# A change to a kernel

A Trainium2 kernel in Tile. Each change is traced through the code before it is run; then its result is given, and at the end why.

## The inputs

From the reference program:

~~~python
D_MODEL = 1024
BATCH = 1
SEQ = 512
DEPTH = 4
CHUNK = 64
QBLOCK = 128
ROPE_THETA = 10000.0
EPS = 1e-6
N_MIXERS = 3
N_A = (DEPTH + 2) // 3
N_B = (DEPTH + 1) // 3
N_C = DEPTH // 3
A_WIDTH = D_MODEL
CONV_WIDTH = 3
B_HEADS = 16
B_HEAD_DIM = 64
B_WIDTH = B_HEADS * B_HEAD_DIM
IDX_HEADS = 8
IDX_DIM = 64
IDX_ROPE_DIM = 32
TOPK_MAX = 256
B_IN_COLS = 4 * B_WIDTH + IDX_HEADS * IDX_DIM + IDX_DIM + IDX_HEADS
C_HEADS = 16
C_Q_LORA = 384
C_KV_LORA = 256
C_NOPE = 64
C_ROPE = 32
C_V = 64
C_QK = C_NOPE + C_ROPE
C_WIDTH = C_HEADS * C_V
C_IN_COLS = C_Q_LORA + C_KV_LORA + C_ROPE + C_WIDTH
DEPTH_2 = 1
CTX_LEN = 256
GRID_W = 64
NA_HEADS = 8
HEAD_DIM = 64
NA_WIDTH = NA_HEADS * HEAD_DIM
NA_WIN_ROWS = 8
NA_WIN_COLS = 16
GM_GROUPS = 8
GM_CHUNK = 128
GM_WIDTH = D_MODEL // 2
GM_GROUP_DIM = GM_WIDTH // GM_GROUPS
PEER_HEADS = 8
PEER_N_KEYS = 128
PEER_EXPERTS = PEER_N_KEYS * PEER_N_KEYS
PEER_TOPK = 16
PEER_QDIM = 256
PEER_HALF = PEER_QDIM // 2
PEER_BLOCK = 128
def setup_inputs(seed=0):
    out = dict(first_inputs(seed))
    for name, value in second_inputs(seed + 1).items():
        if name != "x":
            out[name + "_2"] = value
    return out
def setup_inputs(seed=0):
    import zlib
    import numpy as np
    out = dict(_drawn_inputs(seed))
    spreads = {}
    factors = {'a_conv_b': 2.838,
     'b_norm': 4.298,
     'b_q_norm': 8.0,
     'b_k_norm': 8.0,
     'c_norm': 8.0,
     'c_q_lat_norm': 8.0,
     'c_kv_lat_norm': 8.0,
     'c_q_norm': 8.0,
     'c_k_norm': 8.0,
     'ctx_2': 8.0,
     'c_ctx_2': 5.755,
     'ada_b_2': 4.896,
     'norm1_g_2': 28.963,
     'norm2_g_2': 200.0,
     'na_rpb_2': 200.0,
     'gm_ln_g_2': 200.0,
     'gm_bs_2': 64.0,
     'w_proj_a_2': 3.868,
     'final_g_2': 180.287,
     'peer_u_2': 2.773}
    for name, (base, spread) in spreads.items():
        noise = np.random.default_rng([zlib.crc32(name.encode()), seed]).standard_normal(out[name].shape)
        drawn = base * np.exp(spread * noise) if base else spread * noise
        out[name] = __import__('jax').numpy.asarray(drawn.astype(out[name].dtype))
    for name, factor in factors.items():
        out[name] = (out[name] * factor).astype(out[name].dtype)
    return out
~~~

## The kernel

This version passes the check below. Parts that the changes do not touch are left out, as marked.

~~~python
import itertools
import numpy as np
from contextlib import ExitStack, contextmanager
import concourse.bacc as bacc
import concourse.bass as bass
import concourse.tile as tile
from concourse import bass_utils, mybir
from concourse._compat import with_exitstack
F32 = mybir.dt.float32
F32R = mybir.dt.float32r
I32 = mybir.dt.int32
U32 = mybir.dt.uint32
AF = mybir.ActivationFunctionType
OP = mybir.AluOpType
AX = mybir.AxisListType
PSUM = bass.MemoryType.PSUM
D = 1024
KD = 8
S = 512
NT = 4
EPS = 1e-6
BIG = 1e30
AHEAD = 21
MORE = 12
EARLY = 4
CLOCK = (0.9, 2.5, 1.2)
SGB = 10
TD = 3
ND = TD * 128
BY_ACT = (2, 6)
S_AT = (1, 5)
CAND = [(a, 16 // (a + 1)) for a in range(8)]
class Stream:
    def __init__(self, nc, pools, units, ahead_load, ahead_split):
        self.nc, (self.raw, self.hi, self.lo) = nc, pools
        self.more = None
        self.units, self.pos, self.loaded, self.split = units, 0, 0, 0
        self.al, self.asp = ahead_load, ahead_split
        self.r, self.hl = {}, {}
    def pump(self):
        nc = self.nc
        while self.loaded < min(len(self.units), self.pos + self.al):
            key, ap = self.units[self.loaded]
            pool = self.more if self.more and self.loaded % 3 == 0 else self.raw
            t = pool.tile([128, ap.shape[1]], F32, name="wraw")
            nc.sync.dma_start(t, ap)
            self.r[self.loaded] = t
            self.loaded += 1
            self._split(self.pos + self.asp)
        self._split(self.pos + self.asp)
    def _split(self, upto):
        nc = self.nc
        while self.split < min(self.loaded, upto):
            t = self.r.pop(self.split)
            n = t.shape[1]
            h = self.hi.tile([128, n], F32R, name="whi")
            nc.scalar.activation(h, t, AF.Copy)
            l = self.lo.tile([128, n], F32R, name="wlo")
            nc.vector.tensor_tensor(l, t, h.bitcast(F32), OP.subtract)
            self.hl[self.split] = (h, l)
            self.split += 1
    def next(self, key):
        assert self.units[self.pos][0] == key, (self.units[self.pos][0], key)
        self.pos += 1
        self.pump()
        return self.hl.pop(self.pos - 1)
@with_exitstack
def program(ctx, tc, A, out, upto=99, dbg=None):
    nc = tc.nc
    V, SC, G, PE = nc.vector, nc.scalar, nc.gpsimd, nc.tensor
    dbg = dbg or {}
    const = ctx.enter_context(tc.tile_pool(name="const", bufs=1))
    bigp = ctx.enter_context(tc.tile_pool(name="big", bufs=5))
    wraw = ctx.enter_context(tc.tile_pool(name="wraw", bufs=2))
    whi = ctx.enter_context(tc.tile_pool(name="whi", bufs=4))
    wlo = ctx.enter_context(tc.tile_pool(name="wlo", bufs=4))
    sm = ctx.enter_context(tc.tile_pool(name="sm", bufs=2))
    w2 = ctx.enter_context(tc.tile_pool(name="w2", bufs=8))
    psp = {}
    @contextmanager
    def layer_pools(l):
        g = 2 if l in (1, 2) else 3
        with tc.tile_pool(name=f"g{l}", bufs=g, space=PSUM) as psp["g"], tc.tile_pool(name=f"a{l}", bufs=8 - g, space=PSUM) as psp["a"]:
            with tc.tile_pool(name=f"layer{l}", bufs=1) as lp:
                yield lp
    dram = ctx.enter_context(tc.tile_pool(name="dram", bufs=1, space=bass.MemoryType.DRAM))
    def big(shape, dt, name):
        return bigp.tile(shape, dt, name=name, tag="big")
    def bank(shape=(128, S), pool="a"):
        return psp[pool].tile(list(shape), F32, name="bank" + pool, tag="bank" + pool)
    def gbank():
        return bank(pool="g")
    def tmp(shape, dt=F32, name="w2"):
        return w2.tile(shape, dt, name=name, tag="w2")
    ldp = ctx.enter_context(tc.tile_pool(name="ld", bufs=2))
    def loaded(src, shape=(128, S), pool=None):
        t = pool.tile(list(shape), F32, name="z") if pool else ldp.tile(list(shape), F32, name="ld", tag="ld")
        nc.sync.dma_start(t, src)
        return t
    units = []
    def plan(name, order=None):
        a = A[name]
        n = a.shape[0]
        for i in (order if order is not None else range(n)):
            units.append(((name, i), a[i]))
    plan("a_in0")
# ... lines 107 to 133 left out
    for m in range(0, 16, 2):
        plan("p_wq", [m, m + 1])
        plan("p_keys", [m, m + 1])
        if m >= 16 - 2 * EARLY:
            plan("p_u", [m // 2 - 8 + EARLY])
    plan("p_u", list(range(EARLY, AHEAD + MORE)))
    for i in range(128):
        plan("p_v", [i])
        if MORE <= i < 128 - AHEAD:
            plan("p_u", [i + AHEAD])
    W = Stream(nc, (wraw, whi, wlo), units, 4, 2)
    gains = const.tile([128, 53], F32, name="gains")
# ... lines 146 to 152 left out
    ident = const.tile([128, 128], F32, name="ident")
    nc.sync.dma_start(ident, A["ident"])
    ones = const.tile([128, 1], F32, name="ones")
    V.memset(ones, 1.0)
    conv = const.tile([128, 2, 4, KD], F32, name="conv")
    nc.sync.dma_start(conv, A["conv"])
    W.al = 4
    accp = ctx.enter_context(tc.tile_pool(name="acc", bufs=1))
    def rsqrt(v, n, name):
        y = sm.tile([128, n], F32, name="rs_y" + name)
        t = sm.tile([128, n], F32, name="rs_t" + name)
        V.tensor_scalar(y.bitcast(I32), v.bitcast(I32), -0.5, 1597463007.0, OP.mult, OP.add)
        for _ in range(3):
            V.scalar_tensor_tensor(t, y, -0.5, v, OP.mult, OP.mult)
            V.tensor_tensor(t, t, y, OP.mult)
            V.scalar_tensor_tensor(y, t, 1.5, y, OP.add, OP.mult)
        return y
    class Normed:
        def __init__(self, gain, shift=None, n=S, tiles=None, sums=None):
            self.gain, self.shift, self.n, self.tiles, self.sums = gain, shift, n, tiles, sums
            self.src = {}
            if shift is None:
                self.alloc()
        def alloc(self):
            self.h, self.l = self.tiles or (big([128, KD, self.n], F32R, "XH"), big([128, KD, self.n], F32R, "XL"))
        def add(self, k, x):
# ... lines 179 to 184 left out
            if k == 0:
                self.acc = self.sums[0] if self.sums else accp.tile([128, self.n], F32, name="acc", tag="acc")
                SC.activation(self.acc, x, AF.Square)
            else:
                sq = tmp([128, self.n])
                SC.activation(sq, x, AF.Square)
                V.tensor_tensor(self.acc, self.acc, sq, OP.add)
        def form(self, k, ts=slice(None)):
            x = self.src[k][:, ts]
            a = tmp(x.shape)
            V.scalar_tensor_tensor(a, x, self.gain[:, k:k + 1], self.row[:, ts], OP.mult, OP.mult)
            b = self.shift[:, k:k + 1]
            SC.activation(self.h[:, k, ts], a, AF.Identity, bias=b)
            V.scalar_tensor_tensor(self.l[:, k, ts], a, b, self.h[:, k, ts].bitcast(F32), OP.add, OP.subtract)
        def finish(self, row=True):
# ... lines 200 to 203 left out
            v = sm.tile([128, nt], F32, name="nv")
            V.tensor_scalar(v, ps[:, :nt], 1.0 / D, EPS, OP.mult, OP.add)
            self.r = rsqrt(v, nt, "n")
            if row:
# ... lines 208 to 210 left out
                self.row = self.sums[1] if self.sums else accp.tile([128, self.n], F32, name="row", tag="acc")
                SC.activation(self.row, pr[:, :self.n], AF.Copy)
    def gemm_t(ps, w, xh, xl, kk, o=0, ks=None):
        h, l = w
        for k in ks or range(kk):
            a, b = (x[:, o + k * 128:o + (k + 1) * 128] for x in (h, l))
            PE.matmul(ps, a, xh[:, k, :], start=k == 0, stop=False)
            PE.matmul(ps, a, xl[:, k, :], start=False, stop=False)
            PE.matmul(ps, b, xh[:, k, :], start=False, stop=k == kk - 1)
    def gemm_pair(keys, nrm, mix):
        ws, ps = [W.next(k) for k in keys], [gbank() for _ in keys]
        for ks in [[k] for k in range(KD)] if mix else [range(KD)]:
            for a in range(2):
                gemm_t(ps[a], ws[a], nrm.h, nrm.l, KD, ks=ks)
        return ps
    def split(src, h, l, scale=None):
        SC.activation(h, src, AF.Copy)
        V.tensor_tensor(l, src, h.bitcast(F32), OP.subtract)
    def short_conv(j, nrm, after, lp, src, dst, side):
        U = [lp.tile([128, S + 2], F32, name=f"u{i}") for i in range(2)]
        for u in U:
            V.memset(u[:, 0:2], 0.0)
        OH = big([128, KD, S], F32R, "OH")
        OL = big([128, KD, S], F32R, "OL")
        for m in range(KD):
            ps = {}
            for i, part in enumerate(("z", "c", "h", "b")):
# ... lines 238 to 243 left out
                if m == 0 and i == 0:
                    nrm.finish(row=True)
                    r2 = lp.tile([128, S], F32, name="r2")
# ... lines 247 to 269 left out
        out_proj(f"a_out{j}", OH, OL, after, src, dst)
    def out_proj(name, oh, ol, after, src, dst, gate=None):
        for m in range(KD):
            w = W.next((name, m))
# ... lines 274 to 285 left out
    def gain(i):
        return gains[:, 8 * i:8 * i + 8]
    rows = const.tile([128, A["rows"].shape[1]], F32, name="rows")
    def row(name):
        o, n = ROWS[name]
        return rows[:, o:o + n]
    trig = const.tile([128, 2, NT, 48], F32, name="trig")
# ... lines 293 to 315 left out
    def rope_tables(lp, half, lo, g=None, scale=1.0, name="", tiles=None):
        c, s = tiles or (lp.tile([128, NT, 2 * half], F32, name=name + x) for x in "cs")
# ... lines 318 to 329 left out
    def rope(x, c, s, half, nh, out=None):
        n = nh * 2 * half
        a = tmp([128, nh, 2 * half])
        b = tmp([128, nh, 2 * half])
        V.tensor_tensor(a, x, c[:, None, :].to_broadcast([128, nh, 2 * half]), OP.mult)
        V.tensor_tensor(b[:, :, :half], x[:, :, half:], s[:, None, :half].to_broadcast([128, nh, half]), OP.mult)
        V.tensor_tensor(b[:, :, half:], x[:, :, :half], s[:, None, half:].to_broadcast([128, nh, half]), OP.mult)
        V.tensor_tensor(x if out is None else out, a, b, OP.add)
    def rope4(x, c, s, half, nh):
        n = 2 * half
        a = tmp([128, NT, nh, n])
        b = tmp([128, NT, nh, n])
        def bc(y):
            return y[:, :, None, :].to_broadcast([128, NT, nh, y.shape[2]])
        V.tensor_tensor(a, x, bc(c), OP.mult)
        V.tensor_tensor(b[:, :, :, :half], x[:, :, :, half:], bc(s[:, :, :half]), OP.mult)
        V.tensor_tensor(b[:, :, :, half:], x[:, :, :, :half], bc(s[:, :, half:]), OP.mult)
        V.tensor_tensor(x, a, b, OP.add)
    def gemm_n(keys, c, kqs, xh, xl, evac, nt=NT):
        us = [W.next(k) for k in keys]
        blocks = [(h[:, q * c:(q + 1) * c], l[:, q * c:(q + 1) * c]) for (h, l), n in zip(us, kqs) for q in range(n)]
        for t in range(nt):
            ps = gbank()[:, :c]
            for k, (wh, wl) in enumerate(blocks):
                a, b = (x[:, k, t * 128:(t + 1) * 128] for x in (xh, xl))
                PE.matmul(ps, a, wh, start=k == 0, stop=False)
                PE.matmul(ps, a, wl, start=False, stop=False)
                PE.matmul(ps, b, wh, start=False, stop=k == len(blocks) - 1)
            evac(t, ps)
    def gemm_m(key, n, xh, xl, scale, out):
# ... lines 360 to 371 left out
        for t in range(NT):
            out(t, p[:, t * n:(t + 1) * n])
    def pair_t(src):
        p = bank()
        for t in range(NT):
            PE.transpose(p[:, t * 128:(t + 1) * 128], src(t), ident)
        h, l = tmp([128, S], F32R), tmp([128, S], F32R)
        split(p, h, l)
        return h, l
    def dots(o, q, k, qs, ks):
        PE.matmul(o, q[0][qs], k[0][ks], start=True, stop=False)
        PE.matmul(o, q[0][qs], k[1][ks], start=False, stop=False)
        PE.matmul(o, q[1][qs], k[0][ks], start=False, stop=True)
    class Fixed:
        def __init__(self, pool, **tiles):
            self.pool, self.tiles = pool, {n: itertools.cycle(t) for n, t in tiles.items()}
        def tile(self, shape, dt, name, bufs):
            if name not in self.tiles:
                return self.pool.tile(shape, dt, name=name, bufs=bufs)
            return next(self.tiles[name])
    chunk_mask = const.tile([128, S], F32, name="chunk_mask")
    V.memset(chunk_mask, 0.0)
    V.memset(chunk_mask[0:64, S - 64:], BIG)
    def softmax(lg, mask, p, rs):
        mn = sm.tile([128, 1], F32, name="mn", bufs=8)
        V.tensor_tensor_reduce(p, lg, mask, 1.0, 0.0, OP.add, OP.max, mn)
        V.tensor_scalar(mn, mn, -1.0, None, OP.mult)
        SC.activation(p, p, AF.Exp, bias=mn, accum_out=rs)
    def scores(at, q, k, qs, f, masks, rs):
        banks = [bank() for _ in range(3)]
        lg = {3: banks[0], 2: banks[1][:, :384], 0: banks[1][:, 384:], 1: banks[2][:, :256]}
        P = {}
        mn = sm.tile([128, NT], F32, name="mn4")
        for t in lg:
            dots(lg[t], q, k, (qs, slice(t * 128, t * 128 + 128)), (qs, slice(0, 128 * (t + 1))))
        for t in lg:
            P[t] = at.tile([128, 128 * (t + 1)], F32, name=f"p{t}", bufs=2)
# ... lines 409 to 413 left out
    def values(at, po, P, vh, vl):
        todo = []
        for n, blocks in enumerate(((0,), (1, 3), (2,), ())):
            if blocks:
# ... lines 418 to 424 left out
                h, l = (at.tile([128, at_], F32R, name=f"{x}{n}", bufs=2) for x in "hl")
# ... lines 426 to 434 left out
    def attention(at, lp, parts, v, sz, masks, OH, OL, hook):
        P, rs, y = {}, {}, {}
        def first(m, a):
            if a == 0:
                rs[m] = sm.tile([128, 2, NT], F32, name="rs")
            P[m, a] = scores(at, *ops.pop((m, a)), masks, rs[m][:, a])
        def second(m, a):
            if a == 0:
                y[m] = lp.tile([128, S], F32, name="y")
# ... lines 444 to 463 left out
    def spare_of(OH, OL):
        def at(g):
            return [x[:, 6 - g % 2 * 2:8 - g % 2 * 2].rearrange("p a (t d) -> p (a t) d", d=256) for x in (OH, OL)]
        return at
    def sums_inverse(rs):
        V.reciprocal(rs, rs)
        w = tmp([128, NT, 2, 64])
        V.tensor_copy(w, rs.rearrange("p a t -> p t a")[:, :, :, None].to_broadcast([128, NT, 2, 64]))
        p = bank()
        for t in range(NT):
            PE.transpose(p[:, t * 128:(t + 1) * 128], w[:, t].rearrange("p a d -> p (a d)"), ident)
        return p
    def gates_out(name, nrm):
        sz = dram.tile([KD, 128, S], F32, name=name)
        for m in range(KD):
            w = W.next((name, m))
            ps = gbank()
            gemm_t(ps, w, nrm.h, nrm.l, KD)
            z = tmp([128, S])
            V.tensor_tensor(z, ps, nrm.row, OP.mult)
            SC.activation(z, z, AF.Silu)
            nc.sync.dma_start(sz[m], z)
        return sz
    def dsa(nrm, after, lp, src, dst):
        cq, sq_ = rope_tables(lp, 32, 0, row("b_q"), -0.125, "rq")
        ck, sk = rope_tables(lp, 32, 0, row("b_k"), 1.0, "rk")
        QS = big([128, 4096], F32, "QS")
        QI = QS[:, :2048].rearrange("p (t d) -> p t d", t=NT)
        ci, si = rope_tables(lp, 16, 32, tiles=[QS[:, o:o + 128].rearrange("p (t d) -> p t d", t=NT) for o in (3744, 3872)])
        KI = QS[:, 2048:2048 + 544].rearrange("p (t d) -> p t d", t=NT)
        nrm.finish()
        def ev_qi(c):
            def evac(t, ps):
                x = QI[:, t, c * 256:(c + 1) * 256]
                SC.activation(x, ps, AF.Copy, scale=nrm.r[:, t:t + 1])
                x = x.rearrange("p (h d) -> p h d", d=64)[:, :, :32]
                rope(x, ci[:, t], si[:, t], 16, 4)
            return evac
        def ev_ki(t, ps):
            SC.activation(KI[:, t, 64:], ps, AF.Copy, scale=nrm.r[:, t:t + 1])
            rope(KI[:, t, None, 64:96], ci[:, t], si[:, t], 16, 1)
            V.tensor_copy(KI[:, t, :64], KI[:, t, 64:128])
# ... lines 506 to 508 left out
        wi = lp.tile([128, NT, 8], F32, name="wi")
# ... lines 510 to 527 left out
        def topk(t):
            n = 128 * (t + 1)
            x = score[t]
            V.memset(x[0:64, n - 64:n], -3.0e38)
            for _ in range(16):
                m8 = sm.tile([128, 8], F32, name="m8")
                V.max(m8, x)
                V.match_replace(x, m8, x, -3.2e38)
            V.tensor_scalar(x, x, -3.1e38, BIG, OP.is_gt, OP.mult)
            masks[t] = x
        def project(s_):
            qk = []
            for j, (name, c, s) in enumerate((("q2", cq, sq_), ("k2", ck, sk))):
                ss = sm.tile([128, NT, 4], F32, name=f"ss{j}")
                x4 = lp.tile([128, NT, 256], F32, name=name, bufs=2)
                def evac(t, ps):
                    q2 = tmp([128, 4, 64])
                    SC.activation(x4[:, t], ps, AF.Copy, scale=nrm.r[:, t:t + 1])
                    SC.activation(q2.rearrange("p h d -> p (h d)"), ps, AF.Square, scale=nrm.r[:, t:t + 1])
                    V.tensor_reduce(ss[:, t], q2, AX.X, OP.add)
# ... lines 548 to 550 left out
            v = spare(s_) if s_ < 3 else [lp.tile([128, NT, 256], F32R, name=f"v{x}") for x in "hl"]
            def evac(t, ps):
                SC.activation(v[0][:, t], ps, AF.Copy, scale=nrm.r[:, t:t + 1])
                V.scalar_tensor_tensor(v[1][:, t], ps, nrm.r[:, t:t + 1], v[0][:, t].bitcast(F32), OP.mult, OP.subtract)
            gemm_n([("b_in", (8 + s_) * 2 + u) for u in range(2)], 256, (4, 4), nrm.h, nrm.l, evac)
            rq = sm.tile([128, 2, 4, NT], F32, name="rq", bufs=3)
            done[s_] = qk[0][0], qk[1][0], v, rq
            for i in range(2):
                for j, (x4, ss, c, s) in enumerate(qk):
                    h2 = slice(2 * i, 2 * i + 2)
                    x = x4.rearrange("p t (h d) -> p t h d", d=64)[:, :, h2]
                    rms = sm.tile([128, NT, 2], F32, name="rms")
# ... lines 563 to 573 left out
        def parts(m, a):
            s_, i = divmod(m, 2)
            if a == 0:
                q, k = done[s_][:2]
                ds = slice(128 * i, 128 * i + 128)
                cur[m] = pair_t(lambda t: q[:, t, ds]), pair_t(lambda t: k[:, t, ds])
            return (*cur[m], slice(64 * a, 64 * a + 64), done[s_][3][:, :, 2 * i + a])
        def hook(n):
            if n in (2, 6):
                step[0] = project((n + 6) // 4)
            next(step[0], None)
        step = [iter(())]
        done = {}
        at = Fixed(lp, p3=[QS[:, :512], QS[:, 512:1024]], p2=[QS[:, 1024:1408], QS[:, 1408:1792]],
                   p1=[QS[:, 1792:2048], QS[:, 2048:2304]], p0=[QS[:, 2304:2432], QS[:, 2432:2560]])
        sz = gates_out("b_z", nrm)
        OH = big([128, KD, S], F32R, "OH")
        OL = big([128, KD, S], F32R, "OL")
# ... lines 592 to 601 left out
    def mla(nrm, after, lp, src, dst):
        C1, C2 = (big([128, 8, S], F32R, n) for n in ("CH", "CL"))
        CH, CL = C1[:, :5], C2[:, :5]
        cq, sq_ = rope_tables(lp, 16, 32, row("c_q")[:, 64:], -float(np.float32(96 ** -0.5)), "mq")
        ck, sk = rope_tables(lp, 16, 32, row("c_k")[:, 64:], 1.0, "mk")
        qg, gg = (lp.tile([96, 1], F32, name=n) for n in ("qg", "gg"))
# ... lines 608 to 611 left out
        fac = lp.tile([128, 2, NT], F32, name="fac")
# ... lines 613 to 631 left out
        v8 = sm.tile([128, 2, NT], F32, name="v8")
        r2 = sm.tile([128, NT], F32, name="r2x")
# ... lines 634 to 639 left out
        KR = lp.tile([128, NT, 32], F32, name="KR")
        kr2 = lp.tile([128, NT], F32, name="kr2")
        def ev_kr(t, ps):
            SC.activation(KR[:, t], ps, AF.Copy, scale=nrm.r[:, t:t + 1])
            q2 = sm.tile([128, 32], F32, name="krq")
            SC.activation(q2, KR[:, t], AF.Square, accum_out=kr2[:, t:t + 1])
            rope(KR[:, t, None, :], ck[:, t], sk[:, t], 16, 1)
        gemm_m(("c_kr", 0), 32, nrm.h, nrm.l, nrm.r, ev_kr)
        def project(g):
            qk = QK[:, :3072] if g % 2 else lp.tile([128, 3072], F32, name="mqk")
            qk = qk.rearrange("p (a t h d) -> p a t h d", a=2, t=NT, h=4)
            Q, K = qk[:, 0], qk[:, 1]
            v = spare(g) if g < 3 else [x[:, 0:2].rearrange("p a (t d) -> p (a t) d", d=256) for x in (CH, CL)]
            ss = sm.tile([128, 2, NT, 4], F32, name="ssm")
            def ev_q(t, ps):
                q2 = tmp([128, 4, 96])
                SC.activation(Q[:, t].rearrange("p h d -> p (h d)"), ps, AF.Copy, scale=fac[:, 0, t:t + 1])
                SC.activation(q2.rearrange("p h d -> p (h d)"), ps, AF.Square, scale=fac[:, 0, t:t + 1])
                V.tensor_reduce(ss[:, 0, t], q2, AX.X, OP.add)
            gemm_n([("c_uqa", g), ("c_uqb", g)], 384, (2, 1), CH[:, 0:3], CL[:, 0:3], ev_q)
            yield
            def ev_kv(t, ps):
                f = fac[:, 1, t:t + 1]
                ps = ps.rearrange("p (h d) -> p h d", d=128)
                q2 = tmp([128, 4, 64])
                SC.activation(q2, ps[:, :, :64], AF.Square, scale=f)
                V.tensor_reduce(ss[:, 1, t], q2, AX.X, OP.add)
                V.tensor_scalar(ss[:, 1, t], ss[:, 1, t], kr2[:, t:t + 1], None, OP.add)
                SC.activation(K[:, t, :, :64], ps[:, :, :64], AF.Copy, scale=f)
                vh, vl = (x[:, t].rearrange("p (h d) -> p h d", d=64) for x in v)
                SC.activation(vh, ps[:, :, 64:], AF.Copy, scale=f)
                V.scalar_tensor_tensor(vl, ps[:, :, 64:], f, vh.bitcast(F32), OP.mult, OP.subtract)
            gemm_n([("c_ukv", g)], 512, (2,), CH[:, 3:5], CL[:, 3:5], ev_kv)
            rq = sm.tile([128, 2, 4, NT], F32, name="rq", bufs=3)
# ... lines 674 to 682 left out
                def rb(a, n):
                    return r[:, a, :, h2, None].to_broadcast([128, NT, 2, n])
# ... lines 685 to 689 left out
        def parts(m, a):
            g, i = divmod(m, 2)
            out = []
            for j, x in enumerate(done[g][:2]):
# ... lines 694 to 696 left out
                h, l = (lp.tile([128, S], F32R, name="qk", bufs=8) for _ in range(2))
# ... lines 698 to 704 left out
        def hook(n):
            if n in (-2, 2, 6):
                step[0] = project((n + 6) // 4)
            next(step[0], None)
# ... lines 709 to 711 left out
        QK = big([128, 4096], F32, "QK")
        at = Fixed(lp, p3=[QK[:, 3072:3584], QK[:, 3584:]], h2=[C1[:, 5, :256], C1[:, 6, :256]], l2=[C1[:, 5, 256:], C1[:, 6, 256:]],
                   h0=[C1[:, 7], C2[:, 5]], l0=[C2[:, 6], C2[:, 7]])
        sz = gates_out("c_z", nrm)
        OH = big([128, KD, S], F32R, "OH")
        OL = big([128, KD, S], F32R, "OL")
# ... lines 718 to 722 left out
    ada = const.tile([128, 6, KD], F32, name="ada")
    adac = const.tile([128, 2, KD], F32, name="adac")
    def conditions(n):
        cbs = big([128, 2, D], F32, "cbs")
        for i, c in enumerate(("c", "c_ctx")[:n]):
            nc.sync.dma_start(cbs[:, i], A[c].to_broadcast([128, D]))
            SC.activation(cbs[:, i], cbs[:, i], AF.Silu)
        return cbs
    def ada_part(lp, n):
        w = lp.tile([128, D], F32, name="adaw", bufs=2)
        nc.sync.dma_start(w, A["ada_w"][n])
        c, k = divmod(n, KD)
        if c < 2:
            half = sm.tile([128, 2], F32, name="half")
# ... lines 737 to 749 left out
    adab = const.tile([128, 6, KD], F32, name="adab")
    nc.sync.dma_start(adab, A["ada_b"])
    modg = const.tile([128, 3, KD], F32, name="modg")
    hc = []
    def ctx_norm():
        raw = big([128, KD + 2, 256], F32, "ctx")
        nc.sync.dma_start(raw[:, :KD], A["ctxT"])
        HC = big([128, 2, KD, 256], F32R, "HC")
        n = Normed(modg[:, 1], adac[:, 0], 256, (HC[:, 0], HC[:, 1]), (raw[:, KD], raw[:, KD + 1]))
        n.alloc()
        for k in range(KD):
            n.add(k, raw[:, k, :])
        n.finish()
        for k in range(KD):
            n.form(k)
        return n
    def second(nrm, after, lp, src, dst):
        def ctx_keys(w):
            pc = gbank()
            gemm_t(pc[:, :256], w, hc[0].h, hc[0].l, KD)
            CK = lp.tile([128, 2, 256], F32R, name="nck", bufs=NT)
            split(pc[:, :256], CK[:, 0], CK[:, 1])
            return CK
        def ctx_values(w):
            pc = gbank()
            gemm_t(pc[:, :256], w, hc[0].h, hc[0].l, KD)
            vt = tmp([128, 256])
            SC.activation(vt, pc[:, :256], AF.Copy)
            p = bank()
            for b in range(2):
                PE.transpose(p[:, b * 128:(b + 1) * 128], vt[:, b * 128:(b + 1) * 128], ident)
            CV = lp.tile([128, 2, 256], F32R, name="ncv", bufs=NT)
            split(p[:, :256], CV[:, 0], CV[:, 1])
            return CV
# ... lines 784 to 791 left out
        bs = sm.tile([128, 8], F32, name="gbs")
        nc.sync.dma_start(bs, A["gm_bs"])
        lng = loaded(A["gm_ln"].to_broadcast([128, 512]))
        UV = big([128, 2, NT, 512], F32, "UV")
        stats = sm.tile([128, NT, 2, 6], F32, name="bn", bufs=1)
        def ev_u(c):
            def evac(t, ps):
                SC.activation(UV[:, 0, t, c * 256:(c + 1) * 256], ps, AF.Gelu_apprx_tanh)
            return evac
        def ev_v(c):
            def evac(t, ps):
                v = UV[:, 1, t, c * 256:(c + 1) * 256]
                SC.activation(v, ps, AF.Gelu_apprx_tanh)
                V.bn_stats(stats[:, t, c], v)
                if c:
                    v = UV[:, 1, t]
                    mv = sm.tile([128, 2], F32, name="mv")
                    V.bn_aggr(mv, stats[:, t])
                    V.tensor_scalar(mv[:, 1:2], mv[:, 1:2], EPS, None, OP.add)
                    r = rsqrt(mv[:, 1:2], 1, "b")
                    V.tensor_scalar(v, v, mv[:, 0:1], r, OP.subtract, OP.mult)
                    V.tensor_tensor(v, v, lng, OP.mult)
# ... lines 814 to 816 left out
        def cols_first(ps):
            return ps.rearrange("p (r c) -> p c r", c=64)
# ... lines 819 to 840 left out
        YS = {1: big([128, 2, NT, S], F32R, "YB")}
        def project(m):
            KK, VV, QQ = (lp.tile([128, 2, S], F32R, name=n, bufs=2) for n in ("kk", "vv", "qq"))
# ... lines 844 to 871 left out
        bias = [lp.tile([128, S], F32, name=f"bias{i}") for i in range(2)]
# ... lines 873 to 876 left out
        def first(m, a):
            QQ, KK, _, CK, _ = done[m]
            hd = 2 * m + a
            pp = slice(64 * a, 64 * a + 64)
            if a == 0:
                rs[m] = sm.tile([128, 2, NT], F32, name="rs")
            P[m, a] = []
            for cb in range(NT):
# ... lines 885 to 887 left out
                lg = bank()
                qs = (pp, slice(cb * 128, cb * 128 + 128))
                dots(lg[:, :256], QQ, CK, qs, (pp, slice(0, 256)))
                if cb < 3:
                    dots(lg[:, 256:], QQ, KK, qs, (pp, slice(cb * 128, cb * 128 + 256)))
                else:
                    dots(lg[:, 256:384], QQ, KK, qs, (pp, slice(384, 512)))
                    dots(lg[:, 384:], QQ, KK, qs, (pp, slice(0, 128)))
                p = tmp([128, S]) if a else lp.tile([128, S], F32, name="np", bufs=4)
                softmax(lg, bt, p, rs[m][:, a, cb:cb + 1])
                P[m, a].append(p)
        def second_(m, a):
            _, _, VV, _, CV = done[m]
            pp = slice(64 * a, 64 * a + 64)
            ph = P.pop((m, a))
            if a == 0:
                y[m] = tmp([128, S])
            po = bank()
            todo = []
            for j in range(5):
# ... lines 908 to 925 left out
                if j:
                    jj, use, h, l = todo.pop(0)
                    for n, (vv, b, o, c) in enumerate(use):
                        vh, vl = (x[:, b * 128:(b + 1) * 128] for x in vv)
                        o, c = slice(*o), slice(*c)
                        PE.matmul(po[:, o], vh, h[:, c], start=jj == 0, stop=False)
                        PE.matmul(po[:, o], vh, l[:, c], start=False, stop=False)
                        PE.matmul(po[:, o], vl, h[:, c], start=False, stop=jj == 3 and n == len(use) - 1)
            SC.activation(y[m][pp], po[pp], AF.Copy)
            if a:
                y_ = y.pop(m)
                V.tensor_tensor(y_, y_, sums_inverse(rs.pop(m)), OP.mult)
                split(y_.rearrange("p (c r) -> p c r", r=8), cols_first(YS[0][:, 0, m]), cols_first(YS[0][:, 1, m]))
        for _ in project(0):
# ... lines 940 to 953 left out
        sg = dram.tile([2, KD, 128, S], F32, name="sg")
# ... lines 955 to 961 left out
        MH = big([128, KD, S], F32R, "MH")
        ML = big([128, KD, S], F32R, "ML")
        for m in range(KD):
# ... lines 965 to 973 left out
            split(t_[0], MH[:, m], ML[:, m])
        out_proj("w_out", MH, ML, after, src, dst, gate=ada[:, 2])
    def peer(nrm, lp):
        W.more = lp
# ... lines 978 to 981 left out
        x4 = dram.tile([NT, 128, D], F32, name="x4")
        gsp = dram.tile([32, 128, ND // 32, 128], F32, name="gsp")
        identr = lp.tile([128, 128], F32R, name="identr")
        V.tensor_copy(identr, ident)
        iota = lp.tile([128, 128], F32, name="iota")
        nc.sync.dma_start(iota, A["iota"].to_broadcast([128, 128]))
        sgb = big([128, SGB, ND], F32, "sgb")
        sg = {}
        sgd = dram.tile([MORE, 128, ND], F32, name="sgd")
        def sg_tile(i):
            return sgb[:, i % AHEAD] if i % AHEAD < SGB else lp.tile([128, ND], F32, name="sg", bufs=AHEAD - SGB)
        def gr_tile():
            return lp.tile([128, 4 * ND], F32, name="gr", bufs=2)
        def s_part(zero=0.0):
            i = len(sg)
            w = W.next(("p_u", i))
            ps = bank([128, ND])
            gemm_t(ps, w, nrm.h[:, :, :ND], nrm.l[:, :, :ND], KD)
            wait = AHEAD <= i < AHEAD + MORE
            sg[i] = gr_tile()[:, :ND] if wait else sg_tile(i)
            SC.activation(sg[i], ps, AF.Gelu_apprx_tanh, bias=zero)
            if wait:
                SC.dma_start(sgd[i - AHEAD], sg[i])
        vi = lp.tile([128, 2, NT, 8, 2, 16], F32, name="vi", tag="vi")
        val, ix = vi[:, 0], vi[:, 1].bitcast(U32)
        for m in range(16):
            if m % 2 == 0:
# ... lines 1009 to 1014 left out
            for t in range(NT):
                ts = slice(t * 128, t * 128 + 128)
                PE.matmul(sc[:, t], qh[:, ts], kh, start=True, stop=False)
                PE.matmul(sc[:, t], qh[:, ts], kl, start=False, stop=False)
# ... lines 1019 to 1021 left out
            for t in range(NT):
                v, n = val[:, t, m // 2, m % 2], ix[:, t, m // 2, m % 2]
                V.max(v[:, :8], x[:, t])
                V.max_index(n[:, :8], v[:, :8], x[:, t])
                V.match_replace(x[:, t], v[:, :8], x[:, t], -3.0e38)
                V.max(v[:, 8:], x[:, t])
                V.max_index(n[:, 8:], v[:, 8:], x[:, t])
            if m % 2 and m >= 16 - 2 * EARLY:
                s_part()
        idx = lp.tile([128, 128], I32, name="idx")
        gate = lp.tile([128, 128], F32, name="gate")
        ei = lp.tile([128, 128], I32, name="ei")
        cs, cm, ce = (lp.tile([128, 8, 56], F32, name=f"cand{i}") for i in range(3))
        for x, pad in ((cs, -3.3e38), (ce, 0.0)):
            V.memset(x[:, :, 50:], pad)
        rk = lp.tile([128, 8, 56], U32, name="rk")
        bs, be = (lp.tile([128, 8, 16], F32, name=f"best{i}") for i in range(2))
        def choose(t):
            g = gate if t >= TD else lp.tile([128, 128], F32, name="g", tag="g")
            def candidates():
                ixf = tmp([128, 8, 2, 16])
                V.tensor_copy(ixf, ix[:, t])
                V.tensor_scalar(ixf[:, :, 0], ixf[:, :, 0], 128.0, 15.0 * 16384 + 1, OP.mult, OP.add)
                for src, o in ((val[:, t], cs), (ixf, ce)):
                    at = 0
                    for a, n in CAND:
                        V.tensor_tensor(o[:, :, at:at + n], src[:, :, 0, a:a + 1].to_broadcast([128, 8, n]), src[:, :, 1, :n], OP.add)
                        at += n
                    V.tensor_tensor(o[:, :, at:at + 8], src[:, :, 0, 8:], src[:, :, 1, 0:1].to_broadcast([128, 8, 8]), OP.add)
            def pick(h):
                V.max(bs[:, h, :8], cs[:, h])
                V.match_replace(cm[:, h], bs[:, h, :8], cs[:, h], -3.2e38)
                V.max(bs[:, h, 8:], cm[:, h])
                V.match_replace(cm[:, h], bs[:, h, 8:], cm[:, h], -3.2e38)
                for c in range(0, 56, 8):
                    V.max_index(rk[:, h, c:c + 8], cs[:, h, c:c + 8], bs[:, h])
            def weigh():
                gv = g.rearrange("p (h k) -> p h k", k=16)
                V.tensor_tensor(gv, bs, bs[:, :, 0:1].to_broadcast([128, 8, 16]), OP.subtract)
                SC.activation(g, g, AF.Exp)
                z = lp.tile([128, 8], F32, name="gz")
                V.tensor_reduce(z, gv, AX.X, OP.add)
                V.reciprocal(z, z)
                V.tensor_tensor(gv, gv, z[:, :, None].to_broadcast([128, 8, 16]), OP.mult)
            def keys():
                V.scalar_tensor_tensor(rk.bitcast(F32), rk, -16384.0, ce, OP.mult, OP.add)
                V.scalar_tensor_tensor(cm, cm, -3.2e38, rk.bitcast(F32), OP.is_equal, OP.mult)
            def order(h):
                V.max(be[:, h, :8], cm[:, h])
                V.match_replace(cm[:, h], be[:, h, :8], cm[:, h], -1.0)
                V.max(be[:, h, 8:], cm[:, h])
            def ids():
                V.tensor_scalar(ei, be.rearrange("p h k -> p (h k)"), -1.0, None, OP.add)
            def each(f):
                return [lambda h=h: f(h) for h in range(8)]
            return g, [candidates] + each(pick) + [keys, weigh] + each(order) + [ids]
        def residual(t):
            for a in range(2):
                xn = tmp([128, 512])
                p = bank([128, 512])
                for k in range(4):
                    PE.transpose(p[:, k * 128:(k + 1) * 128], nrm.src[4 * a + k][:, t * 128:(t + 1) * 128], ident)
                SC.activation(xn, p, AF.Copy)
                SC.dma_start(x4[t, :, a * 512:(a + 1) * 512], xn)
        def columns(g):
            nf = tmp([128, 2, 128])
            ni = tmp([128, 2, 128], I32)
            V.tensor_scalar(ni[:, 0], ei, 7, 127, OP.logical_shift_right, OP.bitwise_and)
            V.tensor_scalar(ni[:, 1], ei, 127, None, OP.bitwise_and)
            V.tensor_copy(nf, ni)
            p = bank([128, 3, 128])
            for a, x in enumerate((nf[:, 1], g, nf[:, 0])):
                PE.transpose(p[:, a], x, ident)
            T = hn.rearrange("p (a c x) -> p a c x", a=2, c=4)[:, next(turn)]
            SC.activation(T[:, :3], p, AF.Copy)
            SC.activation(T[:, 3], p[:, 1], AF.Copy, scale=-1.0)
            cols.append(T)
        def one_hots(t, T, steps):
            for q in range(4):
                st = big([128, 128, 32], F32, "stage")
                for r in range(8):
                    t0 = q * 32 + r * 4
                    oj, oi = tmp([128, 4, 128]), tmp([128, 4, 128])
                    many = iota[:, None, :].to_broadcast([128, 4, 128])
                    def each(c):
                        return T[:, c, t0:t0 + 4, None].to_broadcast([128, 4, 128])
                    if r in BY_ACT:
                        V.tensor_tensor(oj, many, each(0), OP.is_equal)
                        for a in range(4):
                            w, i, nw = (T[:, c, t0 + a:t0 + a + 1] for c in (1, 2, 3))
                            SC.activation(oi[:, a], iota, AF.Abs, scale=-1.0, bias=i)
                            SC.activation(oi[:, a], oi[:, a], AF.Relu, scale=nw, bias=w)
                    else:
                        for a in range(4):
                            j, w = (T[:, c, t0 + a:t0 + a + 1] for c in range(2))
                            V.tensor_scalar(oj[:, a], iota, j, w, OP.is_equal, OP.mult)
                        V.tensor_tensor(oi, many, each(2), OP.is_equal)
                    ps = bank([128, 4, 128])
                    for a in range(4):
                        PE.matmul(ps[:, a], oj[:, a], oi[:, a], start=True, stop=True)
                    SC.activation(st[:, :, r * 4:r * 4 + 4].rearrange("p i t -> p t i"), ps, AF.Copy)
                    if steps and r:
                        steps.pop(0)()
                    if len(sg) < AHEAD + MORE - 3 and r in S_AT:
                        s_part()
                SC.dma_start(gsp[:, :, 4 * t + q].rearrange("c p x -> p c x"), st.rearrange("p (c i) t -> p c (i t)", i=4))
            for f in steps:
                f()
        g, steps = choose(0)
        for n, f in enumerate(steps):
            f()
            if n % 3 == 0 and n < 12:
# ... lines 1134 to 1136 left out
        hn = lp.tile([128, D], F32, name="hn")
        cols, turn = [], itertools.cycle((0, 1))
        columns(g)
        for t in range(TD):
            steps = []
            if t < TD - 1:
                g, steps = choose(t + 1)
                steps.append(lambda: columns(g))
            one_hots(t, cols.pop(), steps)
        while len(sg) < AHEAD + MORE:
            s_part()
        _, steps = choose(TD)
        for a in range(2):
            p = bank([128, 512])
# ... lines 1151 to 1155 left out
        act = lp.tile([128, 128], F32, name="act")
        def fetch(n, u):
            rows = A["p_urows"] if n < 128 else A["p_v"].rearrange("a b d -> (a b) d")
            G.indirect_dma_start(out=u, out_offset=None, in_=rows,
                                 in_offset=bass.IndirectOffsetOnAxis(ap=idx[:, n % 128:n % 128 + 1], axis=0))
        def consume(n, u):
            a = act[:, n % 128:n % 128 + 1]
            if n < 128:
                V.tensor_tensor_reduce(u, u, hn, 1.0, 0.0, OP.mult, OP.add, a)
                if n == 127:
                    SC.activation(act, act, AF.Gelu_apprx_tanh)
                    V.tensor_tensor(act, act, gate, OP.mult)
            elif n == 128:
                V.tensor_scalar(ysum, u, a, None, OP.mult)
            else:
                V.scalar_tensor_tensor(ysum, u, a, ysum, OP.mult, OP.add)
        po = [[gbank() if b + 2 * a < 3 else bank() for b in range(2)] for a in range(TD)]
        def value_part(a, i, wh, wl, w):
            for b in range(2):
                ts, ds = slice(a * 128, a * 128 + 128), slice(b * 512, b * 512 + 512)
                PE.matmul(po[a][b], wh[:, ts], w[0][:, ds], start=i == 0, stop=False)
                PE.matmul(po[a][b], wh[:, ts], w[1][:, ds], start=False, stop=False)
                PE.matmul(po[a][b], wl[:, ts], w[0][:, ds], start=False, stop=i == 127)
        def last_rows():
            rw = big([128, 2, D], F32, "rw")
            nc.sync.dma_start(rw[:, 1], A["final_g"].to_broadcast([128, D]))
            for a in range(2):
                p = bank([128, 512])
                for k in range(4):
                    PE.transpose(p[:, k * 128:(k + 1) * 128], ada[:, 5, 4 * a + k:4 * a + k + 1].to_broadcast([128, 128]), ident)
                SC.activation(rw[:, 0, a * 512:(a + 1) * 512], p, AF.Copy)
            return rw
        def final(t):
            y = big([128, 2, D], F32, "y")
            nc.sync.dma_start(y[:, 0], x4[t])
            for b in range(2):
                ds = slice(b * 512, b * 512 + 512)
                src = po[t][b] if t < TD else ysum[:, ds]
                V.tensor_tensor(y[:, 1, ds], src, rw[:, 0, ds], OP.mult)
            V.tensor_tensor(y[:, 0], y[:, 0], y[:, 1], OP.add)
            ss = sm.tile([128, 1], F32, name="fs")
# ... lines 1197 to 1201 left out
        step, held, fetched = 0, [], []
        clock = np.cumsum([CLOCK[(i >= MORE) + (i >= 128 - AHEAD)] for i in range(128)])
        for i in range(128):
            if i % 4 == 0:
# ... lines 1206 to 1222 left out
            if i < 125:
                for a in range(TD):
                    value_part(a, i, wh, wl, w)
            else:
# ... lines 1227 to 1229 left out
            if steps:
                for f in steps[:3]:
                    f()
                steps = steps[3:]
                if not steps:
                    start = clock[i]
                    V.tensor_scalar(idx, ei, 16383, None, OP.bitwise_and)
                    ysum = lp.tile([128, D], F32, name="ysum", tag="vi")
            else:
# ... lines 1239 to 1243 left out
        assert step == 256 and not fetched
        final(TD)
        for a in range(TD):
            for x in held:
                value_part(a, *x)
            final(a)
    def conv_layer(j):
        def layer(nrm, after, lp, src, dst):
            def side(u):
                if u == 2:
                    ada_part.cb = conditions(2 - j)
                elif u == 3 and j == 0:
                    angles()
                elif u >= 4 and 28 * j + u - 4 < min(28 + 28 * j, 48):
                    ada_part(lp, 28 * j + u - 4)
                if u == 32 and j:
                    hc.append(ctx_norm())
            short_conv(j, nrm, after, lp, src, dst, side)
        return layer
    xd = {0: A["xT"]}
    for l in (1, 2, 3, 4):
        xd[l] = dram.tile([128, KD, S], F32, name=f"xd{l}")
# ... lines 1266 to 1271 left out
        after = Normed(gain(l + 1)) if l < 3 else None
# ... lines 1273 to 1288 left out
def rope_inv():
    return np.concatenate([(10000.0 ** (-np.arange(h, dtype=np.float64) / h)).astype(np.float32) for h in (32, 16)])
# ... lines 1291 to 1305 left out
PIF = float(np.nextafter(np.float32(np.pi), np.float32(0)))
ROWS = {}
def prepare(i):
    f = {k: np.asarray(v) for k, v in i.items()}
    def cols(v):
        return np.ascontiguousarray(v.reshape(-1, 128).T)
    def stat(w, kk=8, ms=1):
        k, n = w.shape
        return np.ascontiguousarray(w.reshape(kk, 128, n // (128 * ms), ms, 128).transpose(2, 1, 3, 0, 4)).reshape(
            n // (128 * ms), 128, ms * kk * 128)
    A = {}
# ... lines 1317 to 1331 left out
    def mov(w, c, kq):
        k, n = w.shape
        return np.ascontiguousarray(w.reshape(k // (128 * kq), kq, 128, n // c, c).transpose(3, 0, 2, 1, 4)).reshape(
            -1, 128, kq * c)
# ... lines 1336 to 1377 left out
def kernel(**inputs):
    arrays = prepare(inputs)
    nc = bacc.Bacc("TRN2", target_bir_lowering=False, num_devices=1)
    aps = {
        n: nc.dram_tensor(f"in_{n}_dram", a.shape, mybir.dt.from_np(a.dtype), kind="ExternalInput").ap()
        for n, a in arrays.items()
    }
    out = nc.dram_tensor("out_0_dram", (1, S, D), F32, kind="ExternalOutput").ap()
# ... lines 1386 to 1391 left out
~~~

## The check

Each version is built for the chip and then run in the instruction-level simulator with its race detector on. The run must end, and the outputs must be finite and agree with the reference within bounds. A version can fail by a data race, a semaphore race, a deadlock, NaN or inf, wrong values, a read of memory that it has not written, or a refusal by the build. The simulator fills memory that was never written with NaN and refuses most reads of bytes that still belong to an earlier tile. Tile gives a tile its slot at its first write; tiles of one tag take their slots in the order in which the code first writes them, while other ready work may be reordered; a deadlock over slots is found when the kernel is built.

## Change 1, to the kernel above

~~~diff
--- before.py
+++ after.py
@@ -22,13 +22,13 @@
 BIG = 1e30
 AHEAD = 21
 MORE = 12
-EARLY = 4
-CLOCK = (0.9, 2.5, 1.2)
+EARLY = 2
+CLOCK = (1.0, 2.5, 0.8)
 SGB = 10
 TD = 3
 ND = TD * 128
 BY_ACT = (2, 6)
-S_AT = (1, 5)
+S_AT = (1, 4, 7)
 CAND = [(a, 16 // (a + 1)) for a in range(8)]
 class Stream:
     def __init__(self, nc, pools, units, ahead_load, ahead_split):
@@ -1004,6 +1004,56 @@
                 SC.dma_start(sgd[i - AHEAD], sg[i])
         vi = lp.tile([128, 2, NT, 8, 2, 16], F32, name="vi", tag="vi")
         val, ix = vi[:, 0], vi[:, 1].bitcast(U32)
+        idx = lp.tile([128, 128], I32, name="idx")
+        gate = lp.tile([128, 128], F32, name="gate")
+        ei = lp.tile([128, 128], I32, name="ei")
+        cs, cm, ce = (lp.tile([128, 8, 56], F32, name=f"cand{i}") for i in range(3))
+        for x, pad in ((cs, -3.3e38), (ce, 0.0)):
+            V.memset(x[:, :, 50:], pad)
+        rk = lp.tile([128, 8, 56], U32, name="rk")
+        bs, be = (lp.tile([128, 8, 16], F32, name=f"best{i}") for i in range(2))
+        def choose(t, part=8):
+            g = gate if t >= TD else lp.tile([128, 128], F32, name="g", tag="g")
+            def candidates(h0):
+                hs = slice(h0, h0 + part)
+                ixf = tmp([128, part, 2, 16])
+                V.tensor_copy(ixf, ix[:, t, hs])
+                V.tensor_scalar(ixf[:, :, 0], ixf[:, :, 0], 128.0, 15.0 * 16384 + 1, OP.mult, OP.add)
+                for src, o in ((val[:, t, hs], cs[:, hs]), (ixf, ce[:, hs])):
+                    at = 0
+                    for a, n in CAND:
+                        V.tensor_tensor(o[:, :, at:at + n], src[:, :, 0, a:a + 1].to_broadcast([128, part, n]), src[:, :, 1, :n], OP.add)
+                        at += n
+                    V.tensor_tensor(o[:, :, at:at + 8], src[:, :, 0, 8:], src[:, :, 1, 0:1].to_broadcast([128, part, 8]), OP.add)
+            def pick(h):
+                V.max(bs[:, h, :8], cs[:, h])
+                V.match_replace(cm[:, h], bs[:, h, :8], cs[:, h], -3.2e38)
+                V.max(bs[:, h, 8:], cm[:, h])
+                V.match_replace(cm[:, h], bs[:, h, 8:], cm[:, h], -3.2e38)
+                for c in range(0, 56, 8):
+                    V.max_index(rk[:, h, c:c + 8], cs[:, h, c:c + 8], bs[:, h])
+            def weigh():
+                gv = g.rearrange("p (h k) -> p h k", k=16)
+                V.tensor_tensor(gv, bs, bs[:, :, 0:1].to_broadcast([128, 8, 16]), OP.subtract)
+                SC.activation(g, g, AF.Exp)
+                z = lp.tile([128, 8], F32, name="gz")
+                V.tensor_reduce(z, gv, AX.X, OP.add)
+                V.reciprocal(z, z)
+                V.tensor_tensor(gv, gv, z[:, :, None].to_broadcast([128, 8, 16]), OP.mult)
+            def keys():
+                V.scalar_tensor_tensor(rk.bitcast(F32), rk, -16384.0, ce, OP.mult, OP.add)
+                V.scalar_tensor_tensor(cm, cm, -3.2e38, rk.bitcast(F32), OP.is_equal, OP.mult)
+            def order(h):
+                V.max(be[:, h, :8], cm[:, h])
+                V.match_replace(cm[:, h], be[:, h, :8], cm[:, h], -1.0)
+                V.max(be[:, h, 8:], cm[:, h])
+            def ids():
+                V.tensor_scalar(ei, be.rearrange("p h k -> p (h k)"), -1.0, None, OP.add)
+            def each(f, hs=range(8)):
+                return [lambda h=h: f(h) for h in hs]
+            picks = [f for h in range(0, 8, part) for f in each(candidates, [h]) + each(pick, range(h, h + part))]
+            return g, picks + [keys, weigh] + each(order) + [ids]
+        g, steps = choose(0, 4)
         for m in range(16):
             if m % 2 == 0:
                 q = gemm_pair([("p_wq", m + a) for a in range(2)], nrm, m == 0)
@@ -1028,53 +1078,8 @@
                 V.max_index(n[:, 8:], v[:, 8:], x[:, t])
             if m % 2 and m >= 16 - 2 * EARLY:
                 s_part()
-        idx = lp.tile([128, 128], I32, name="idx")
-        gate = lp.tile([128, 128], F32, name="gate")
-        ei = lp.tile([128, 128], I32, name="ei")
-        cs, cm, ce = (lp.tile([128, 8, 56], F32, name=f"cand{i}") for i in range(3))
-        for x, pad in ((cs, -3.3e38), (ce, 0.0)):
-            V.memset(x[:, :, 50:], pad)
-        rk = lp.tile([128, 8, 56], U32, name="rk")
-        bs, be = (lp.tile([128, 8, 16], F32, name=f"best{i}") for i in range(2))
-        def choose(t):
-            g = gate if t >= TD else lp.tile([128, 128], F32, name="g", tag="g")
-            def candidates():
-                ixf = tmp([128, 8, 2, 16])
-                V.tensor_copy(ixf, ix[:, t])
-                V.tensor_scalar(ixf[:, :, 0], ixf[:, :, 0], 128.0, 15.0 * 16384 + 1, OP.mult, OP.add)
-                for src, o in ((val[:, t], cs), (ixf, ce)):
-                    at = 0
-                    for a, n in CAND:
-                        V.tensor_tensor(o[:, :, at:at + n], src[:, :, 0, a:a + 1].to_broadcast([128, 8, n]), src[:, :, 1, :n], OP.add)
-                        at += n
-                    V.tensor_tensor(o[:, :, at:at + 8], src[:, :, 0, 8:], src[:, :, 1, 0:1].to_broadcast([128, 8, 8]), OP.add)
-            def pick(h):
-                V.max(bs[:, h, :8], cs[:, h])
-                V.match_replace(cm[:, h], bs[:, h, :8], cs[:, h], -3.2e38)
-                V.max(bs[:, h, 8:], cm[:, h])
-                V.match_replace(cm[:, h], bs[:, h, 8:], cm[:, h], -3.2e38)
-                for c in range(0, 56, 8):
-                    V.max_index(rk[:, h, c:c + 8], cs[:, h, c:c + 8], bs[:, h])
-            def weigh():
-                gv = g.rearrange("p (h k) -> p h k", k=16)
-                V.tensor_tensor(gv, bs, bs[:, :, 0:1].to_broadcast([128, 8, 16]), OP.subtract)
-                SC.activation(g, g, AF.Exp)
-                z = lp.tile([128, 8], F32, name="gz")
-                V.tensor_reduce(z, gv, AX.X, OP.add)
-                V.reciprocal(z, z)
-                V.tensor_tensor(gv, gv, z[:, :, None].to_broadcast([128, 8, 16]), OP.mult)
-            def keys():
-                V.scalar_tensor_tensor(rk.bitcast(F32), rk, -16384.0, ce, OP.mult, OP.add)
-                V.scalar_tensor_tensor(cm, cm, -3.2e38, rk.bitcast(F32), OP.is_equal, OP.mult)
-            def order(h):
-                V.max(be[:, h, :8], cm[:, h])
-                V.match_replace(cm[:, h], be[:, h, :8], cm[:, h], -1.0)
-                V.max(be[:, h, 8:], cm[:, h])
-            def ids():
-                V.tensor_scalar(ei, be.rearrange("p h k -> p (h k)"), -1.0, None, OP.add)
-            def each(f):
-                return [lambda h=h: f(h) for h in range(8)]
-            return g, [candidates] + each(pick) + [keys, weigh] + each(order) + [ids]
+            if 8 <= m < 13:
+                steps.pop(0)()
         def residual(t):
             for a in range(2):
                 xn = tmp([128, 512])
@@ -1127,7 +1132,6 @@
                 SC.dma_start(gsp[:, :, 4 * t + q].rearrange("c p x -> p c x"), st.rearrange("p (c i) t -> p c (i t)", i=4))
             for f in steps:
                 f()
-        g, steps = choose(0)
         for n, f in enumerate(steps):
             f()
             if n % 3 == 0 and n < 12:
~~~

### Trace

1. Hunks in order.
 - Hunk 1 sets `EARLY` 4→2, `CLOCK` to (1.0, 2.5, 0.8) and `S_AT` to (1, 4, 7). It touches the order of `units`, the times of `s_part` (tags `sg`, `gr`, `banka`) and the pacing array `clock`.
 - Hunk 2 moves `idx, gate, ei, cs, cm, ce, rk, bs, be` and `choose` ahead of the `m` loop. It gives `choose` a `part`, splits `candidates` by heads, and calls `choose(0, 4)` early.
 - Hunk 3 removes the old definitions and pops one step at the end of each trip with `8 <= m < 13`.
 - Hunk 4 removes the later `g, steps = choose(0)`.

2. `EARLY` and the weight stream. Does every `W.next` still meet the key that it asserts?
 - Planning uses `if m >= 16 - 2 * EARLY: plan("p_u", [m // 2 - 8 + EARLY])`. With 2, m=12 plans p_u 0 and m=14 plans p_u 1.
 - The list `range(EARLY, AHEAD + MORE)` then gives 2..32.
 - Consumption is `if m % 2 and m >= 16 - 2 * EARLY: s_part()`, at m=13 and m=15, with `i = len(sg)` 0 and 1.
 - Pair 12,13 finishes its p_wq and p_keys by the end of trip 13, so p_u 0 is next; the same holds for pair 14,15. The middle of `one_hots` and the `while` loop consume only p_u, in rising order up to 32. The later p_v and p_u plans do not contain `EARLY`.
 - The total of units is the same, so unit indices from p_v on are unchanged. The choice `self.loaded % 3 == 0` may send other units to `lp`, but both pools already carry 1024-wide units. The keys match.

3. `S_AT`, counted. The guard is `len(sg) < AHEAD + MORE - 3`, which is 30.
 - Previously there were 4 early calls and 2 per `q` over 12 `q` trips: 28 if the left-out lines in the initial step loop add none. Now there are 2 early calls and 3 per `q`: on the same condition, 2 + 28 reaches the cap in the tenth `q`. Then `while len(sg) < AHEAD + MORE` runs to 33 either way.
 - Slots: tiles 0..9 go to `sgb[:, i]`, and 10..20 are eleven `sg` tiles with `bufs=AHEAD - SGB` = 11. Tiles 21..32 take `gr_tile()`, whose reader is `SC.dma_start(sgd[i - AHEAD], sg[i])`. That DMA comes right after the write, so two `gr` slots rotate without needing anything later.
 - r=4 and r=7 are not in `BY_ACT`, and such a difference would only alter which ops surround the call. The bank taken by `s_part` is evacuated by its own Gelu, which comes before any further bank is asked for.
 - At r=7 of q=2 the popped step can be `columns(g)` (7+7+7 = 21 pops against 20 steps plus columns). It takes a bank and empties it by its own two copies before `s_part` takes another. No cycle arises.

4. Moved tiles. Are they written before being read, and do they cost space?
 - The same names and shapes come from `lp`, once each, so the pool's tags do not grow.
 - `V.memset(x[:, :, 50:], pad)` now runs before the loop. `CAND` counts 16+8+5+4+3+2+2+2 = 42, plus 8 gives 50 columns, so memset plus `candidates` cover all 56 of a head.
 - `vi`, `val` and `ix` are defined just above, so `choose` closes over existing names.

5. Early pops. Do they read heads not yet produced?
 - The list for part=4 is candidates(0), pick 0..3, candidates(4), pick 4..7, keys, weigh, order 0..7, ids: 21 entries.
 - Trip m writes `val[:, t, m // 2, m % 2]`, so heads 0..3 are complete after m=7. At m=8 the pop is candidates(0), reading `ix[:, 0, 0:4]` and `val[:, 0, 0:4]`, all written.
 - m=9..12 pop pick 0,1,2,3, each reading `cs[:, h]` for h below 4, written at m=8 with the pad.
 - Would a sixth pop occur? `8 <= m < 13` gives exactly five. candidates(4) is left for after m=15, when heads 4..7 exist. This closes on the bound 13.

6. Late binding. `each(candidates, [h])` uses `lambda h=h: f(h)`, which binds the value; `part` belongs to that call of `choose`. Calls `choose(t + 1)` and `choose(TD)` use part=8, where `range(0, 8, 8)` gives one candidates(0) over all heads, which is the former list of 20.

7. Shapes with part=4. `ixf` is [128,4,2,16], and `tensor_copy` from the U32 slice [128,4,2,16] fills all of it. `o` is `cs[:, hs]`, [128,4,56], and the operands are [128,4,n]. All are SBUF operands starting at partition 0 on VectorE, so the different-quadrant hang in the Trainium skill's "VectorE: DVE Perf Modes" cannot apply. `w2` gets one extra temporary at m=8 whose last reader is within the same step, so its slot frees without waiting on later code.

8. Dependences in the loop. VectorE writes of `vi` for m=8.. and reads of heads 0..3 touch different elements. Every moved reader is a traced instruction, so its waits on `vi`, `cs`, `cm`, `rk` and `bs` are generated. `cm[:, h]` is written whole by `match_replace` before the second max reads it.

9. `g` and the rest of the steps. `g` is requested early but first written in `weigh`, after the loop. `columns(g)` reads it before `choose(1)`'s weigh writes the next tile of tag `g`, as program order shows. Lines 1009-1014 and 1019-1021 are left out, so whether they rebind `g` or `steps` cannot be shown; the printed loop names include `q, sc, qh, kh, kl, x, v, n, ts`.

10. The remaining initial steps. After five pops, 16 remain; `n % 3 == 0 and n < 12` still gives n = 0, 3, 6, 9, four firings. Had fewer than ten steps remained, a firing would be lost; 16 is enough. The body is left out, but it runs as often as before.

11. `CLOCK`. `np.cumsum` over 12 values of 1.0, 95 of 2.5 and 21 of 0.8 is increasing, and `start = clock[i]` is taken as before. The steps list for `choose(TD)` still has 20 entries, so three per trip empties it at the same i. The pacing lines 1239-1243 are left out. `assert step == 256 and not fetched` guards the end; the printed lines show only different weights in a monotonic array, with fetches and consumes still in code.

12. Weighing. The riskiest new access is the read of `val` and `ix` by candidates(0) at m=8, and heads 0..3 are closed by `val[:, t, m // 2, m % 2]` at m=7. The stream assertion closes at m=13 and 15. What remains open is the pacing in unseen lines. The forecast is a pass.

Verdict before the run: it passes the check (chance of passing: 88 in 100).

### Result

The version passed the check.

## Why change 1 passed

A near version read memory that it had not written, or went out of bounds:

~~~text
RuntimeError: Attempt to read data for sbuf tensor vi_14773 (id: 1968) accessed memory that's potentially conflicting with
  - nck_11257 (line 770, id: 1561)
~~~

From that version to this one:

~~~diff
--- before.py
+++ after.py
@@ -1079,5 +1079,5 @@
             if m % 2 and m >= 16 - 2 * EARLY:
                 s_part()
-            if 8 <= m < 15:
+            if 8 <= m < 13:
                 steps.pop(0)()
         def residual(t):
~~~

The riskiest spot is selection steps for token tile 0 running inside the `m` loop while `vi` is still being filled. Trip m writes `val[:, t, m // 2, m % 2]` and the matching `ix`, so head h is complete only after trip 2h+1.

`choose(0, 4)` lists candidates(0), picks 0 to 3, candidates(4), picks 4 to 7 and the rest. `if 8 <= m < 13` pops five: candidates(0) at m=8, when heads 0 to 3 are complete (m=7), then picks 0 to 3, which read only `cs` rows already formed. candidates(4) waits until after the loop.

With `8 <= m < 15` there are seven pops. The sixth, at the end of m=13, is candidates(4), which reads `ix[:, 0, 4:8]` and `val[:, 0, 4:8]`. Head 7 is written in trips 14 and 15, so its part of `vi` had no write yet. The message fits: a read of `vi_14773` met bytes still counted as `nck`, an earlier layer's tile. It does not name the reading instruction, but of the two steps that the bound 15 adds to the loop, candidates(4) and pick 4, only candidates(4) reads `vi`.

The deciding rule, reading only what has been written under that tile, comes from the check and the message; the order comes from the code.

The trace in hindsight. Step 5 decided it: it counted five pops, placed candidates(4) after m=15 and named the bound 13, exactly the line on which the near version differs. Recounts hold: 2 + 31 and 4 + 29 are both 33 p_u units, 42 + 8 is 50 columns, 21 − 5 leaves 16 steps, and the clock has 12, 95 and 21 entries. Step 2's remark on 1024-wide units, step 9's on rebinding, step 10's unseen body and step 11's pacing rested on left-out lines; the pass settles in the simulator that none of these broke this version. It settles nothing about the chip, where no run is shown.

To carry over. When selection steps are popped inside the loop that fills their input, count the pops per trip and compare the highest head each step reads with the trip that writes its last half.
